# A change to a kernel

A Trainium2 kernel in Tile for eight cores. Each change is traced through the code before it is run; then its result is given, and at the end why.

## The inputs

From the reference program:

~~~python
D_MODEL = 1024
BATCH = 1
SEQ = 256
DEPTH = 4
HEAD_DIM = 64
N_HEADS = D_MODEL // HEAD_DIM
SWA_KV_HEADS = max(1, N_HEADS // 8)
N_MIXERS = 3
SB_BLOCK = 128
MOBA_BLOCK = 256
MOBA_TOPK = 3
MOBA_QCHUNK = 16
SWA_WINDOW = 128
ROPE_THETA = 10000.0
D_FF = -(-8 * D_MODEL // (3 * 256)) * 256
EPS = 1e-6
kernel_name = "hybrid_sb_moba_swa_adaln_trunk"
_drawn_inputs = setup_float32
def setup_float32(seed: int = 0) -> dict:
    key = jax.random.key(0)
    ks = jax.random.split(key, 20)
    d = D_MODEL
    hd = N_HEADS * HEAD_DIM
    n_sb, n_moba, n_swa = (DEPTH + 2) // 3, (DEPTH + 1) // 3, DEPTH // 3
    def nrm(k, shape, scale):
        return jax.random.normal(k, shape, jnp.float32) * scale
    return {
        "x": nrm(ks[0], (BATCH, SEQ, d), 1.0),
        "c": nrm(ks[1], (BATCH, d), 1.0),
        "ada_w": nrm(ks[2], (DEPTH, d, 6 * d), 0.5 * d ** -0.5),
        "ada_b": nrm(ks[3], (DEPTH, 6 * d), 0.02),
        "norm_gain": 1.0 + nrm(ks[4], (DEPTH, 2, d), 0.02),
        "ffn_w_gate": nrm(ks[5], (DEPTH, d, D_FF), d ** -0.5),
        "ffn_w_up": nrm(ks[6], (DEPTH, d, D_FF), d ** -0.5),
        "ffn_w_down": nrm(ks[7], (DEPTH, D_FF, d), D_FF ** -0.5),
        "sb_w_in": nrm(ks[8], (n_sb, d, 3 * hd), d ** -0.5),
        "sb_w_out": nrm(ks[9], (n_sb, hd, d), hd ** -0.5),
        "moba_w_in": nrm(ks[10], (n_moba, d, 3 * hd), d ** -0.5),
        "moba_qk_gain": 1.0 + nrm(ks[11], (n_moba, 2, HEAD_DIM), 0.02),
        "moba_w_out": nrm(ks[12], (n_moba, hd, d), hd ** -0.5),
        "swa_w_in": nrm(ks[13], (n_swa, d, (N_HEADS + 2 * SWA_KV_HEADS) * HEAD_DIM), d ** -0.5),
        "swa_qk_gain": 1.0 + nrm(ks[14], (n_swa, 2, HEAD_DIM), 0.02),
        "swa_sinks": nrm(ks[15], (n_swa, N_HEADS), 0.5),
        "swa_w_out": nrm(ks[16], (n_swa, hd, d), hd ** -0.5),
    }
def setup_float32(seed=0):
    import zlib
    import numpy as np
    out = dict(_drawn_inputs(seed))
    spreads = {}
    factors = {'norm_gain': 4.028, 'moba_qk_gain': 8.0, 'swa_qk_gain': 8.0, 'swa_sinks': 200.0}
    for name, (base, spread) in spreads.items():
        noise = np.random.default_rng([zlib.crc32(name.encode()), seed]).standard_normal(out[name].shape)
        drawn = base * np.exp(spread * noise) if base else spread * noise
        out[name] = __import__('jax').numpy.asarray(drawn.astype(out[name].dtype))
    for name, factor in factors.items():
        out[name] = (out[name] * factor).astype(out[name].dtype)
    return out
def setup_inputs():
    return {k: jnp.asarray(v).astype(jnp.bfloat16) for k, v in setup_float32(0).items()}
~~~

## The kernel

This version passes the check below.

~~~python
import numpy as np
import concourse.bass as bass
from concourse import mybir
F32 = mybir.dt.float32
F16 = mybir.dt.float16
BF = mybir.dt.bfloat16
I32 = mybir.dt.int32
A = mybir.AluOpType
AF = mybir.ActivationFunctionType
ALL = ("core_a", "core_b", "hbm")
RG = [list(range(8))]
L = 4
EPS = 1e-6
NEG = -1e30
KIND = ["sb", "moba", "swa", "sb"]
def input_shard_spec():
    return {
        "ada_w": (None, None, ALL),
        "ada_b": (None, ALL),
        "ffn_w_gate": (None, None, ALL),
        "ffn_w_up": (None, None, ALL),
        "ffn_w_down": (None, ALL, None),
        "sb_w_out": (None, ALL, None),
        "moba_w_out": (None, ALL, None),
        "swa_w_out": (None, ALL, None),
        "swa_sinks": (None, ALL),
    }
def _tables():
    p = np.arange(128)
    ident = np.eye(128, dtype=np.float32)
    blk = np.where((p[:, None] // 64) == np.arange(2)[None, :], 16.0, 0.0).astype(np.float32)
    perm = np.where(p[:, None] == (p[None, :] ^ 32), 1.0, 0.0).astype(np.float32)
    d = p % 64
    inv = (1.0 / (np.float32(10000.0) ** (np.arange(0, 64, 2, dtype=np.float32) / np.float32(64)))).astype(np.float32)
    ang = (np.arange(256, dtype=np.float32)[None, :] * inv[d % 32][:, None]).astype(np.float32)
    cos = np.cos(ang).astype(np.float32)
    sin = (np.sin(ang) * np.where(d < 32, -1.0, 1.0)[:, None]).astype(np.float32)
    first = ident
    second = np.concatenate([perm, cos, sin, blk], 1)
    neg = np.float32(NEG)
    qk_strict = np.where(p[None, :] < p[:, None], 0, neg)
    qk_causal = np.where(p[None, :] <= p[:, None], 0, neg)
    qk_prev = np.where(p[None, :] > p[:, None], 0, neg)
    masks = np.concatenate([qk_strict, qk_prev, qk_causal], 1).astype(np.float32)
    return first, second, masks
def kernel(tc, ins, outs):
    nc = tc.nc
    from contextlib import ExitStack
    with ExitStack() as es:
        Trunk(tc, nc, ins, outs[0], es).run()
ORDER = ""
def op(engine, us, then=0.15, chain=True, need=(), at=()):
    return engine, us, then, chain, (need,) if isinstance(need, str) else need, at
def schedule(streams, fill, marks, order):
    free = {"P": 1.2}
    live = {i: [0.0, g, next(g), []] for i, g in enumerate(streams)}
    def ready(e):
        at = [e[3][k] for k in e[2][5]]
        return max((at or [e[0]]) + [marks[m] for m in e[2][4]])
    def start(e):
        return max(ready(e), free.get(e[2][0], 0.0))
    picks = iter(order)
    while live:
        i = next(picks, None)
        if i is None:
            able = [i for i, e in live.items() if all(m in marks for m in e[2][4])]
            i = min(able, key=lambda i: (start(live[i]), i))
        i = int(i)
        e = live[i]
        engine, us, then, chain, _, _ = e[2]
        idle, t = free.get(engine, 0.0), start(e)
        if engine == "P" and i < 2 and t - idle > FILL_MIN:
            fill(int((t - idle - FILL_SLACK) / FILL_US))
        free[engine] = t + us
        e[3].append(t + us + then)
        if chain:
            e[0] = max(e[0], t + us + then)
        try:
            e[2] = e[1].send(len(e[3]) - 1)
            while isinstance(e[2], str):
                name, _, late = e[2].partition("@")
                marks[name] = e[0] + float(late or 0)
                e[2] = next(e[1])
        except StopIteration:
            del live[i]
FILL_US = 0.135
FILL_MIN = 0.5
FILL_SLACK = 0.3
QUAD = (7.091405209067359, -3.3344031195074244, 4.997372877061841)
CUBE = (10.20238086349761, -4.20187921757607, 7.000817927935437, -6.993052927619673)
class Trunk:
    def __init__(self, tc, nc, ins, out, es):
        self.tc, self.nc, self.ins, self.out, self.es = tc, nc, ins, out, es
        self.const = es.enter_context(tc.sbuf_pool(name="const", bufs=1))
        self.wpool = es.enter_context(tc.sbuf_pool(name="wpool", bufs=1))
        self.adap = es.enter_context(tc.sbuf_pool(name="adap", bufs=2))
        self.workp = es.enter_context(tc.sbuf_pool(name="work", bufs=1))
        self.psum = [es.enter_context(tc.psum_pool(name=f"psum{s}", bufs=4 - s)) for s in range(2)]
        mpool = es.enter_context(tc.psum_pool(name="mpsum", bufs=1))
        self.misc = mpool.tile([128, 256], F32, name="misc")
        self.ada = [None] * L
        self.win = [None] * L
        self.wo = [None] * L
        self.wg = [None] * L
        self.wu = [None] * L
        self.wd = [None] * L
    def ps(self, s, shape, dt, name):
        return self.psum[s].tile(shape, dt, tag=f"ps{s}", name=name)
    def work(self, s, shape, dt, name):
        return self.workp.tile(shape, dt, tag=f"{name}{s}", name=name)
    def c(self, shape, dt, name):
        return self.const.tile(shape, dt, name=name)
    def piece(self, dst, src, hold=True):
        if hold:
            self.nc.gpsimd.memset(dst[(slice(0, 1),) * len(dst.shape)], 0.0)
        self.nc.sync.dma_start(out=dst, in_=src)
    def ada_pieces(self, l, parts=4):
        self.ada[l] = self.adap.tile([128, 8, 768], BF, tag="ada", name=f"ada{l}")
        src = self.ins["ada_w"][l].rearrange("(k p) n -> p k n", p=128)
        n = 8 // parts
        return [(self.ada[l][:, n * i : n * i + n, :], src[:, n * i : n * i + n, :]) for i in range(parts)]
    def qk_pieces(self, l):
        w = self.win[l] = self.wpool.tile([128, 8, 384], BF, name=f"win{l}")
        kind, pid = KIND[l], self.pid
        src = self.ins[kind + "_w_in"][l // 3].rearrange("(k p) n -> p k n", p=128)
        out = [(w[:, :, 0:128], src[:, :, bass.ds(pid * 128, 128)])]
        if kind == "swa":
            out += [(w[:, :, 128 + 64 * h : 192 + 64 * h], src[:, :, bass.ds(self.gid * 64 + 1024, 64)]) for h in range(2)]
        else:
            out.append((w[:, :, 128:256], src[:, :, bass.ds(pid * 128 + 1024, 128)]))
        return out
    def v_pieces(self, l):
        w = self.win[l]
        kind = KIND[l]
        src = self.ins[kind + "_w_in"][l // 3].rearrange("(k p) n -> p k n", p=128)
        if kind == "swa":
            out = [(w[:, :, 256 + 64 * h : 320 + 64 * h], src[:, :, bass.ds(self.gid * 64 + 1152, 64)]) for h in range(2)]
        else:
            out = [(w[:, :, 256:384], src[:, :, bass.ds(self.pid * 128 + 2048, 128)])]
        self.wo[l] = self.wpool.tile([128, 1024], BF, name=f"wo{l}")
        return out + [(self.wo[l][:], self.ins[kind + "_w_out"][l // 3])]
    def up_pieces(self, l):
        out = []
        self.wg[l], self.wu[l], _ = self.ffn_buf[l % 2]
        for t, nm in ((self.wg[l], "ffn_w_gate"), (self.wu[l], "ffn_w_up")):
            src = self.ins[nm][l].rearrange("(k p) n -> p k n", p=128)
            out += [(t[:, 4 * i : 4 * i + 4, 0:352], src[:, 4 * i : 4 * i + 4, :]) for i in range(2)]
        return out
    def down_pieces(self, l):
        t = self.wd[l] = self.ffn_buf[l % 2][2]
        src = self.ins["ffn_w_down"]
        return [(t[:, i, :], src[l, 128 * i : 128 * i + 128, :]) for i in range(2)] + [(t[0:96, 2, :], src[l, 256:352, :])]
    def loader(self):
        def load(pieces, mark, need=()):
            for p in pieces:
                n = p[0].shape[-1]
                us = 128 * p[0].free_size() * 2 / 360e3 * (2 if n <= 128 else 1.06 if n < 512 else 1) + 0.03
                h = yield op("G", 0.06, 1.05, need=need)
                self.piece(*p)
                yield op("Q", us, -1.0, at=(h,))
            yield mark + "@2.0"
        for l in range(L):
            if l:
                yield from load(self.qk_pieces(l), f"qk{l}")
            vs = self.v_pieces(l)
            yield from load(vs[:-1], f"v{l}", () if l else ("first",))
            yield from load(vs[-1:], f"out{l}")
            if l == 0:
                self.nc.gpsimd.dma_start(out=self.masks[:], in_=self.masks_d[:, :])
                h = yield op("G", 0.06, 1.05)
                self.small_loads()
                yield op("Q", 1.0, -1.0, at=(h,))
                yield "small@2.0"
            f = (f"ffn{l - 2}0", f"ffn{l - 2}1") if l > 1 else ()
            yield from load(self.up_pieces(l), f"up{l}", f)
            yield from load(self.down_pieces(l), f"down{l}", f)
            if l + 1 < L:
                if l:
                    yield op("Q", 0.0, 0.0, need=f"mod{l - 1}" if l > 1 else ())
                yield from load(self.ada_pieces(l + 1, 8), f"ada{l + 1}")
    def small_loads(self):
        nc, ins, c = self.nc, self.ins, self.c
        self.second = second = c([128, 642], F32, "second")
        self.piece(second[:], self.second_d[:, :])
        self.perm = second[:, 0:128]
        self.cosT = second[:, 128:384]
        self.sinT = second[:, 384:640]
        self.blk = c([128, 2], F16, "blk")
    def setup(self):
        nc, ins, c = self.nc, self.ins, self.c
        first_np, second_np, masks_np = _tables()
        first_d = nc.inline_tensor(first_np, name="tab_first")
        self.second_d = nc.inline_tensor(second_np, name="tab_second")
        self.masks_d = nc.inline_tensor(masks_np, name="tab_masks")
        c8 = c([8, 128], BF, "c8")
        nc.sync.dma_start(out=c8[:], in_=ins["c"][0].rearrange("(a b) -> a b", a=8))
        ppid = nc.gpsimd.partition_id()
        xin = self.xin = c([32, 1024], BF, "xin")
        for s in range(2):
            nc.gpsimd.dma_start(out=xin[16 * s : 16 * s + 16, :], in_=ins["x"][0, bass.ds(ppid * 16 + 128 * s, 16), :])
        self.ident_t = c([128, 128], F32, "ident")
        ident = self.ident = self.ident_t[:]
        adab = c([24, 128], BF, "adab")
        gain = c([64, 128], BF, "gain")
        ada = iter(self.ada_pieces(0))
        self.piece(*next(ada), hold=False)
        nc.sync.dma_start(out=self.ident_t[:], in_=first_d[:, :])
        self.piece(*next(ada), hold=False)
        nc.sync.dma_start(out=adab[:], in_=ins["ada_b"][:, :].rearrange("l (j p) -> (l j) p", p=128))
        self.piece(*next(ada), hold=False)
        nc.sync.dma_start(out=gain[:], in_=ins["norm_gain"][:, :, :].rearrange("l n (c p) -> (l n c) p", p=128))
        self.piece(*next(ada), hold=False)
        self.pid = nc.sync.partition_id()
        self.gid = self.pid // 4
        qk = self.qk_pieces(0)
        self.piece(*qk[0], hold=False)
        k_dst, k_src = qk[1]
        self.piece(k_dst[:, 0:4, :], k_src[:, 0:4, :], hold=False)
        self.late_k = [(k_dst[:, 4:8, :], k_src[:, 4:8, :])]
        self.warm = c([128, 256], BF, "warm")
        nc.vector.memset(self.warm[:], 1.0)
        ident16 = self.ident16 = c([128, 128], F16, "ident16")
        identb = self.identb = c([128, 128], BF, "identb")
        onesb = self.onesb = c([128, 128], BF, "onesb")
        nc.vector.memset(onesb[:], 1.0 / 1024)
        self.epsm = c([128, 2, 128], BF, "epsm")
        nc.vector.memset(self.epsm[:], 0.0)
        for a, q in enumerate((QUAD, CUBE)):
            left = np.float32(EPS * q[0])
            for row in range(3):
                top = np.float32((left.view(np.uint32) + np.uint32(0x8000) & np.uint32(0xFFFF0000)).view(np.float32))
                nc.vector.memset(self.epsm[32 * row : 32 * row + 1, a, :], float(top))
                left = np.float32(left - top)
        self.ones16 = c([128, 16], BF, "ones16")
        nc.vector.memset(self.ones16[:], 1.0)
        ce = c([8, 128], F32, "ce")
        nc.scalar.activation(ce[:], c8[:], AF.Tanh, scale=0.5)
        nc.vector.tensor_scalar(ce[:], ce[:], 0.5, 0.5, A.mult, A.add)
        nc.vector.tensor_tensor(ce[:], ce[:], c8[:], A.mult)
        pc = self.ps(0, [128, 8], F32, "pc")
        nc.tensor.transpose(pc[:], ce[:], ident[0:8, 0:8])
        cc2 = self.cc2 = c([128, 8, 2], F16, "cc2")
        nc.vector.tensor_copy(cc2[:, :, 0], pc[:])
        nc.vector.tensor_tensor(cc2[:, :, 1], pc[:], cc2[:, :, 0], A.subtract)
        gr = self.gr = c([8, 64], BF, "gr")
        for a, nm in enumerate(("moba_qk_gain", "swa_qk_gain")):
            nc.sync.dma_start(out=gr[4 * a : 4 * a + 2, :], in_=ins[nm][0])
            for u in range(2):
                nc.sync.dma_start(
                    out=gr[4 * a + 2 : 4 * a + 4, 32 * u : 32 * u + 32], in_=ins[nm][0, :, 32 - 32 * u : 64 - 32 * u]
                )
        sinkb = self.sinkb = c([128, 2], BF, "sinkb")
        nc.sync.dma_start(out=sinkb[:], in_=ins["swa_sinks"][:, :].to_broadcast([128, 2]))
        masks = self.masks = c([128, 384], BF, "masks")
        self.zero1 = c([128, 1], F32, "zero1")
        nc.vector.memset(self.zero1[:], 0.0)
        self.sk, self.qz, self.vz = [], [], []
        for s in range(2):
            t = c([128, 2, 128 * (s + 1) + 1], F32, f"sk{s}")
            nc.gpsimd.memset(t[:], 1.0)
            self.sk.append(t)
            t = c([128, 2, 128], F32, f"qz{s}")
            nc.gpsimd.memset(t[:], 0.0)
            self.qz.append(t)
            t = c([128, 2, 192], F16, f"vz{s}")
            nc.gpsimd.memset(t[:], 0.0)
            self.vz.append(t)
        self.kT = c([128, 256], F32, "kT")
        self.ffn_buf = []
        for b in range(2):
            w = [c([128, 8, 384], BF, f"wg{b}"), c([128, 8, 384], BF, f"wu{b}"), c([128, 3, 1024], BF, f"wd{b}")]
            self.ffn_buf.append(w)
            for t in w[:2]:
                nc.gpsimd.memset(t[:, :, 352:384], 0.0)
            nc.gpsimd.memset(w[2][96:128, 2, :], 0.0)
        def two(nm, shape, dt):
            return [c(shape, dt, f"{nm}{s}") for s in range(2)]
        self.hgA = two("hgA", [128, 8, 8, 16], F16)
        self.hgL = two("hgL", [128, 8, 8, 16], F16)
        self.hgF = two("hgF", [128, 8, 8, 16], F16)
        self.rsA = [two(f"rsA{s}", [128, 8, 64], F16) for s in range(2)]
        self.rsF = [two(f"rsF{s}", [128, 8, 64], F16) for s in range(2)]
        self.modall = [c([128, 8, 6], F32, f"mod{l}") for l in range(L)]
        shared = [t[:] for t in (*self.hgA, *self.hgL, *self.hgF, *sum(self.rsA + self.rsF, []), *self.modall)]
        self.cc = self.es.enter_context(self.tc.collective(replica_groups=RG, shared_outs=shared, sems=60))
        self.sem_i = 0
        self.mod = [c([128, 6, 8], F32, f"modl{l}") for l in range(L)]
        self.G = [c([128, 2, 8], F32, f"G{l}") for l in range(L)]
        self.mym = [c([128, 6], F32, f"mym{l}") for l in range(L)]
        nc.vector.tensor_copy(identb[:], ident)
        nc.vector.tensor_copy(ident16[:], ident)
        pt = self.ps(0, [128, 24], BF, "pt")
        nc.tensor.transpose(pt[:], adab[:], identb[0:24, 0:24])
        self.adabT = c([128, 24], F32, "adabT")
        nc.vector.tensor_copy(self.adabT[:], pt[:])
        pm = self.ps(0, [128, 6, 2], F32, "pm")
        self.matvec_rows(pm, 0, range(0, 4))
        self.own_tokens()
        gens, rsts = [], []
        for s in range(2):
            sq = self.work(s, [128, 128], BF, "sq")
            nc.scalar.activation(sq[:], self.xo[s][:], AF.Square, scale=QUAD[0] ** 0.5)
            pms = self.mean_square(s, sq)
            rst = self.work(s, [128, 16], F32, "rst")
            rsts.append((rst, *self.root_tiles(s, 16, "rq")))
            gens.append(self.rsqrt(pms, *rsts[s][1:], QUAD))
        self.matvec_rows(pm, 0, range(4, 6))
        pg = self.ps(1, [128, 64], BF, "pg")
        nc.tensor.transpose(pg[:], gain[:], identb[0:64, 0:64])
        self.gainT = c([128, 64], F32, "gainT")
        self.matvec_rows(pm, 0, range(6, 8))
        for _ in zip(*gens):
            pass
        for g in gens:
            next(g, None)
        nc.vector.tensor_copy(self.gainT[:], pg[:])
        self.mod_send(0, pm, self.late_k[0][0])
        self.xr = []
        for s, (rst, y, _, p) in enumerate(rsts):
            nc.vector.scalar_tensor_tensor(rst[:], p[:], QUAD[2], y[:], A.add, A.mult)
            xr = self.work(s, [128, 8, 16], F32, "xg")
            nc.vector.tensor_tensor(
                xr[:], self.xo[s][:].rearrange("p (c t) -> p c t", c=8),
                rst[:].unsqueeze(1).to_broadcast([128, 8, 16]), A.mult,
            )
            self.xr.append(xr)
        self.mod_finish(0, (0,))
    def first_send(self, s):
        nc = self.nc
        xr = self.xr[s]
        h = yield op("D", 0.2)
        nc.vector.tensor_tensor(xr[:], xr[:], self.bc_t(self.G[0][:, 0, :]), A.mult)
        h16 = self.work(s, [128, 8, 16], F16, "h16")
        sh = self.bc_t(self.modall[0][:].rearrange("p r j -> p (r j)")[:, 0:8])
        h = yield op("D", 0.2)
        nc.vector.tensor_tensor(h16[:], xr[:], sh, A.add)
        yield from self.send(self.hgA[s][:], h16[:], False, at=(h,), repeat="R p c t -> S p R c t")
        if s == 0:
            yield "first"
        l16 = self.work(s, [128, 8, 16], F16, "l16")
        h = yield op("D", 0.2, at=(h,))
        nc.vector.tensor_tensor(xr[:], xr[:], sh, A.add)
        h = yield op("D", 0.2)
        nc.vector.tensor_tensor(l16[:], xr[:], h16[:], A.subtract)
        yield from self.send(self.hgL[s][:], l16[:], repeat="R p c t -> S p R c t")
    def send(self, dst, src, chain=True, us=0.75, at=(), **kw):
        h = yield op("G", 0.35, 0.15, chain, at=at)
        self.exchange(dst, src, **kw)
        return (yield op("Q", us, 0.4, chain, at=(h,)))
    def own_tokens(self):
        nc = self.nc
        self.xo = [self.c([128, 128], F32, f"xo{s}") for s in range(2)]
        pxt = self.ps(0, [128, 8, 32], BF, "pxo")
        for i in range(8):
            nc.tensor.transpose(pxt[:, i, :], self.xin[:, 128 * i : 128 * i + 128], self.identb[0:32, 0:32])
        for s in range(2):
            nc.vector.tensor_copy(
                self.xo[s][:].rearrange("p (c t) -> p c t", c=8), pxt[:, :, 16 * s : 16 * s + 16]
            )
    def rope_setup(self):
        nc = self.nc
        gr2 = self.c([8, 2, 64], BF, "gr2")
        self.rope = {}
        yield op("D", 0.1, 0.1, False, need="small")
        nc.vector.tensor_copy(self.blk[:], self.second[:, 640:642])
        yield op("D", 0.1, need="small")
        nc.vector.tensor_copy(gr2[:], self.gr[:].unsqueeze(1).to_broadcast([8, 2, 64]))
        pgr = self.ps(1, [128, 8], BF, "pgr")
        yield op("P", 0.03, 0.2)
        nc.tensor.transpose(pgr[:], gr2[:].rearrange("p h d -> p (h d)"), self.identb[0:8, 0:8])
        gT = self.c([128, 8], F32, "gT")
        yield op("D", 0.1, 0.2)
        nc.vector.tensor_copy(gT[:], pgr[:])
        self.nsink = self.c([128, 2], F32, "nsink")
        yield op("D", 0.1, 0.2)
        nc.vector.tensor_scalar(self.nsink[:], self.sinkb[:], -1.0, None, A.mult)
        for a, kind in enumerate(("moba", "swa")):
            rc = self.c([128, 2, 256], F32, f"rc{a}")
            rs_ = self.c([128, 2, 256], F32, f"rs{a}")
            for i in range(2):
                sc = 0.125 if i == 0 else 1.0
                yield op("G", 0.45, 0.4, need="small")
                nc.gpsimd.tensor_scalar(rc[:, i, :], self.second[:, 128:384], gT[:, 4 * a + i : 4 * a + i + 1], sc, A.mult, A.mult)
                yield op("G", 0.45, 0.4)
                nc.gpsimd.tensor_scalar(rs_[:, i, :], self.second[:, 384:640], gT[:, 4 * a + 2 + i : 4 * a + 3 + i], sc, A.mult, A.mult)
            self.rope[kind] = (rc, rs_)
    def exchange(self, dst, src, **kw):
        sem = self.cc.sems[self.sem_i]
        self.sem_i += 1
        inc = self.cc.remote_dma_broadcast_einops(dst, src, remote_sem=sem, **kw)
        self.cc.wait_inc(sem, inc, acquire=[dst])
    def mod_matvec(self, l):
        pm = self.ps(0, [128, 6, 2], F32, "pm")
        self.matvec_rows(pm, l, range(8))
        return pm
    def matvec_rows(self, pm, l, rows):
        for k in rows:
            for j in range(6):
                self.nc.tensor.matmul(
                    pm[:, j, :], lhsT=self.ada[l][:, k, 128 * j : 128 * j + 128], rhs=self.cc2[:, k, :],
                    start=k == 0 and j == 0, stop=k == 7, skip_group_check=True,
                )
    def mod_send(self, l, pm, hold=None):
        dst = self.mym[l][:]
        self.nc.vector.tensor_tensor(dst, pm[:, :, 0], self.adabT[:, 6 * l : 6 * l + 6], A.add)
        if hold is not None:
            self.nc.vector.tensor_copy(hold[0:1, 0, 0:1], dst[0:1, 0:1])
            self.nc.sync.dma_start(out=hold, in_=self.late_k[0][1])
        self.nc.vector.tensor_tensor(dst, dst, pm[:, :, 1], A.add)
        self.exchange(self.modall[l][:], dst, repeat="R p j -> S p R j")
    def mod_finish(self, l, parts=(0, 1)):
        nc, mod = self.nc, self.mod[l]
        src = self.modall[l][:].rearrange("p r j -> p (r j)").rearrange("p (v c) -> p v c", c=8)
        for n in range(2):
            if n in parts:
                nc.vector.scalar_tensor_tensor(
                    self.G[l][:, n, :], src[:, 3 * n + 1, :], 1.0,
                    self.gainT[:, 16 * l + 8 * n : 16 * l + 8 * n + 8], A.add, A.mult,
                )
        if 1 in parts:
            nc.vector.tensor_copy(mod[:], src)
            nc.vector.tensor_scalar(mod[:, 5, :], mod[:, 5, :], 0.5, None, A.mult)
    def root_tiles(self, s, n, nm):
        return [self.work(s, [128, n], F32, nm + a) for a in ("y", "r", "p")]
    def rsqrt(self, a, y, r, p, poly):
        nc = self.nc
        yield op("D", 0.08, 0.12)
        nc.vector.tensor_scalar(
            y[:].bitcast(I32), a.bitcast(I32), -0.5, float(0x5F3759DF - (1 << 31 if len(poly) == 4 else 0)), A.mult, A.add
        )
        yield op("D", 0.08, 0.12)
        nc.vector.tensor_tensor(r[:], y[:], y[:], A.mult)
        yield op("D", 0.08, 0.12)
        nc.vector.tensor_tensor(r[:], r[:], a, A.mult)
        for i, b in enumerate(poly[1:-1]):
            yield op("D", 0.08, 0.12)
            nc.vector.scalar_tensor_tensor(p[:], p[:] if i else r[:], b, r[:], A.add, A.mult)
    def mean_square(self, s, sq):
        pms = self.ps(s, [128, 16], F32, "pms")[:]
        self.add_eps(pms, 0)
        for i in range(8):
            self.nc.tensor.matmul(
                pms, lhsT=self.onesb[:], rhs=sq[:, 16 * i : 16 * i + 16], start=False, stop=i == 7, skip_group_check=True
            )
        return pms
    def add_eps(self, dst, a):
        self.nc.tensor.matmul(
            dst, lhsT=self.epsm[:, a, :], rhs=self.ones16[:, 0 : dst.shape[-1]], start=True, stop=False, skip_group_check=True
        )
    def bc_t(self, ap8):
        return ap8.unsqueeze(2).to_broadcast([128, 8, 16])
    def norm_send(self, l, n, s, dst, squares, mark=None):
        nc = self.nc
        x3 = self.xo[s][:].rearrange("p (c t) -> p c t", c=8)
        sq, hs = squares
        xg = self.work(s, [128, 8, 16], F32, "xg")
        hg = yield op("G", 0.36, 0.12, False, f"mod{l}" if l and n == 0 else ())
        nc.gpsimd.tensor_tensor(xg[:], x3, self.bc_t(self.G[l][:, n, :]), A.mult)
        yield op("P", 0.25, 0.2, at=hs)
        pms = self.mean_square(s, sq)
        y, r, p = self.root_tiles(s, 16, "rq")
        for i, o in enumerate(self.rsqrt(pms, y, r, p, QUAD)):
            h = yield o
            if i == 0:
                hy = h
            if i == 1:
                hg = yield op("G", 0.36, 0.14, False, at=(hy, hg))
                nc.gpsimd.tensor_tensor(xg[:], xg[:], y[:].unsqueeze(1).to_broadcast([128, 8, 16]), A.mult)
        yield op("D", 0.2, at=(h, hg))
        nc.vector.scalar_tensor_tensor(xg[:], p[:].unsqueeze(1).to_broadcast([128, 8, 16]), QUAD[2], xg[:], A.add, A.mult)
        h16 = self.work(s, [128, 8, 16], F16, "h16")
        yield op("D", 0.2)
        nc.vector.tensor_tensor(h16[:], xg[:], self.bc_t(self.mod[l][:, 3 * n, :]), A.add)
        if mark:
            yield mark
        yield from self.send(dst[:], h16[:], repeat="R p c t -> S p R c t")
    def residual(self, l, n, s, rs, hq):
        nc = self.nc
        x, t = self.xo[s], self.work(s, [128, 128], F32, "rt")
        sq = self.work(s, [128, 128], BF, "sq")
        hs = []
        for b in range(2):
            pr = self.ps(s, [128, 64], F32, f"pr")
            f = slice(64 * b, 64 * b + 64)
            h = yield op("P", 0.27, 0.2, at=(hq[b],))
            for r in range(8):
                nc.tensor.matmul(pr[:], lhsT=self.ident16[:], rhs=rs[b][:, r, :], start=r == 0, stop=r == 7, skip_group_check=True)
            h = yield op("D", 0.14, 0.13, at=(h,))
            nc.vector.tensor_tensor(
                t[:, f].rearrange("p (c t) -> p c t", c=4), pr[:].rearrange("p (c t) -> p c t", c=4),
                self.mod[l][:, 3 * n + 2, 4 * b : 4 * b + 4].unsqueeze(2).to_broadcast([128, 4, 16]), A.mult,
            )
            h = yield op("D", 0.14, 0.15, at=(h,))
            nc.vector.tensor_tensor(x[:, f], x[:, f], t[:, f], A.add)
            if n == 1 and l + 1 == L:
                yield from self.store(s, b, h)
            else:
                hs.append((yield op("A", 0.14, 0.16, False, at=(h,))))
                nc.scalar.activation(sq[:, f], x[:, f], AF.Square, scale=QUAD[0] ** 0.5)
        return sq, tuple(hs)
    def store(self, s, b, at):
        nc = self.nc
        pf = self.ps(s, [16, 512], F32, "pf")
        h = yield op("P", 0.3, 0.2, False, at=(at,))
        for i in range(4):
            j = 4 * b + i
            nc.tensor.transpose(pf[:, 128 * i : 128 * i + 128], self.xo[s][:, 16 * j : 16 * j + 16], self.ident)
        o16 = self.work(s, [16, 512], BF, f"ob{b}")
        h = yield op("A", 0.48, 0.15, False, at=(h,))
        nc.scalar.copy(o16[:], pf[:])
        dst = self.rsA[s][b][:].rearrange("p r f -> p (r f)").bitcast(BF)
        yield from self.send(dst, o16[:], at=(h,), us=0.38, repeat="R p f -> S (R p) f")
        nc.sync.dma_start(out=self.out[0, 128 * s : 128 * s + 128, 512 * b : 512 * b + 512], in_=dst)
    def send_partial(self, s, mms, dst, mark):
        nc = self.nc
        y16 = [self.work(s, [128, 8, 4, 16], F16, f"y16{b}") for b in range(2)]
        py = [self.ps(s, [128, 4, 128], F32, "py") for _ in range(2)]
        n = len(mms)
        hp, hq = {}, []
        for k, (mm, at) in enumerate(mms):
            for b in range(2):
                hp[b] = yield op("P", 0.28, 0.2, False, at=at)
                for i in range(4):
                    mm(4 * b + i, py[b][:, i, :], k == 0 and i == 0, k == n - 1)
        for b in range(2):
            o = y16[b][:].rearrange("p S c t -> p c S t")
            i_ = py[b][:].rearrange("p c (S t) -> p c S t", S=8)
            h = yield op("A", 0.48, 0.1, b == 1, at=(hp[b],))
            nc.scalar.copy(o, i_)
            if b:
                yield mark
            src = y16[b][:].rearrange("p S c t -> p S (c t)")
            hq.append((yield from self.send(dst[b][:], src, b == 1, 0.38, (h,), rearrange="R p S f -> S p R f")))
        return hq
    def project(self, l, s, i, hs, dst, hk=None):
        n = 8 * len(hs)
        h = yield op(
            "P", 0.068 * n, 0.2 if i else 0.0, i < 2, (f"qk{l}",) if i < 2 else (f"v{l}",), at=() if i < 2 else (hk,)
        )
        for m in range(n):
            self.nc.tensor.matmul(
                dst, lhsT=self.win[l][:, m % 8, 128 * i : 128 * i + 128], rhs=hs[m // 8][:, :, m % 8, :],
                start=m == 0, stop=m == n - 1,
            )
        return h
    def q_k(self, l, s):
        hs = [self.hgA[s]] if l else [self.hgA[s], self.hgL[s]]
        pq = self.ps(s, [128, 2, 128], F32, "pq")
        yield from self.project(l, s, 0, hs, pq[:, 0, :])
        hk = yield from self.project(l, s, 1, hs, pq[:, 1, :])
        return pq, hk
    def v_(self, l, s, hk):
        pqv = self.ps(s, [128, 128], F32, "pqv")
        hv = yield from self.project(l, s, 2, [self.hgA[s]], pqv[:], hk)
        return pqv, hv
    def put_v(self, pqv, s, hv):
        nc = self.nc
        v16 = self.work(s, [128, 128], F16, "v16")
        h = yield op("A", 0.16, 0.18, False, at=(hv,))
        nc.scalar.copy(v16[:], pqv[:])
        pv = self.ps(s, [128, 128], F16, "pv")
        h = yield op("P", 0.07, 0.2, False, at=(h,))
        nc.tensor.transpose(pv[:], v16[:], self.ident16[:])
        h = yield op("A", 0.16, 0.18, False, at=(h,))
        nc.scalar.copy(self.vz[s][:, :, 0:64], pv[:].rearrange("p (h d) -> p h d", h=2))
        return h
    def weigh_values(self, l, s, p16, diag, at, hv):
        nc = self.nc
        nb = s + 1
        a16 = self.work(s, [128, 2, nb, 128], F16, "a16")
        ha = []
        for h in range(2):
            pa = self.ps(s, [128, nb, 128], F32, "pa")
            t = yield op("P", 0.1 * nb, 0.2, False, at=at[h])
            for b in range(nb):
                nc.tensor.matmul(pa[:, b, :], lhsT=p16[:, h, 128 * b : 128 * b + 128], rhs=diag[h], start=True, stop=True)
            ha.append((yield op("A", 0.16 if s == 0 else 0.26, 0.17, at=(t,))))
            nc.scalar.copy(a16[:, h, :, :], pa[:])
        po = self.ps(s, [128, 128], F32, "po")
        terms = [(b, h) for h in range(2) for b in range(nb)]
        yield op("P", 0.13 * nb, 0.2, need=(f"v{l}0", f"out{l}"), at=(*ha, hv))
        for i, (b, h) in enumerate(terms):
            v = self.vz[b][:].rearrange("p a b -> p (a b)")[:, 128 * h : 128 * h + 128]
            nc.tensor.matmul(po[:], lhsT=v, rhs=a16[:, h, b, :], start=i == 0, stop=i == len(terms) - 1)
        o16 = self.work(s, [128, 128], F16, "o16")
        t = yield op("A", 0.16, 0.17)
        nc.scalar.copy(o16[:], po[:])
        def mm(c, dst, start, stop):
            nc.tensor.matmul(dst, lhsT=self.wo[l][:, 128 * c : 128 * c + 128], rhs=o16[:], start=start, stop=stop, skip_group_check=True)
        return (yield from self.send_partial(s, [(mm, (t,))], self.rsA[s], f"wo{l}{s}"))
    def scores(self, l, s, hq, hk, band):
        nc, qz, kT = self.nc, self.qz[s], self.kT
        nk = 128 * (s + 1)
        pz, hz = [], []
        if s == 0:
            yield f"kv{l}"
        m0, m1 = band
        for h in range(2):
            z = self.ps(s, [128, nk], F32, "pz")
            hz.append((yield op("P", 0.35 if s == 0 else 0.6, 0.2, False, need=f"kv{l}" if s else (), at=(hq[h], hk))))
            nc.tensor.matmul(z[:], lhsT=qz[:, h, :], rhs=kT[:, 0:nk], start=True, stop=False, skip_group_check=True)
            nc.tensor.matmul(z[:, nk - (m1 - m0) : nk], lhsT=self.identb[:], rhs=self.masks[:, m0:m1], start=False, stop=True, skip_group_check=True)
            pz.append(z)
        return pz, hz
    def attn_sb(self, l, s):
        nc, qz, kT = self.nc, self.qz[s], self.kT
        pq, hk = yield from self.q_k(l, s)
        if l:
            pqv, hv = yield from self.v_(l, s, hk)
        hkt = yield op("D", 0.2, 0.15, at=(hk,))
        nc.vector.tensor_copy(kT[:, 128 * s : 128 * s + 128], pq[:, 1, :])
        hq = []
        for h in range(2):
            hq.append((yield op("A", 0.16, 0.17, False, at=(hk,))))
            nc.scalar.mul(qz[64 * h : 64 * h + 64, h, :], pq[64 * h : 64 * h + 64, 0, :], 0.125)
        nk = 128 * (s + 1)
        pz, hz = yield from self.scores(l, s, hq, hkt, (0, 128))
        if l == 0:
            pqv, hv = yield from self.v_(l, s, hk)
        keep = self.work(s, [128, 2, nk], F32, "e")
        p16 = self.work(s, [128, 2, nk], F16, "p16")
        sk = self.sk[s]
        hh = []
        for h in range(2):
            hh.append((yield op("A", 0.17 if s == 0 else 0.27, 0.15, at=(hz[h],))))
            nc.scalar.activation(keep[:, h, :], pz[h][:], AF.Tanh, scale=0.5)
        hv = yield from self.put_v(pqv, s, hv)
        yield f"v{l}{s}"
        for h in range(2):
            hh[h] = yield op("D", 0.14 if s == 0 else 0.2, 0.13, at=(hh[h],))
            nc.vector.tensor_scalar(keep[:, h, :], keep[:, h, :], -0.5, 0.5, A.mult, A.add)
        for h in range(2):
            hh[h] = yield op("D", 0.33 if s == 0 else 0.6, 0.13, at=(hh[h],))
            nc.vector.tensor_tensor_scan(
                sk[:, h, 0:nk][:, ::-1], keep[:, h, :][:, ::-1], self.zero1[:].to_broadcast([128, nk]),
                1.0, A.mult, A.add,
            )
            if h == 0:
                hh[0] = yield op("G", 0.36 if s == 0 else 0.68, 0.18, at=(hh[0],))
                nc.gpsimd.tensor_tensor(p16[:, 0, :], sk[:, 0, 1 : nk + 1], sk[:, 0, 0:nk], A.subtract)
        hh[1] = yield op("D", 0.2 if s == 0 else 0.33, 0.15, at=(hh[1],))
        nc.vector.tensor_tensor(p16[:, 1, :], sk[:, 1, 1 : nk + 1], sk[:, 1, 0:nk], A.subtract)
        return (yield from self.weigh_values(l, s, p16, [self.ident16[:]] * 2, [(hh[0],), (hh[1],)], hv))
    def attn_soft(self, l, s):
        nc, qz, kT = self.nc, self.qz[s], self.kT
        swa = KIND[l] == "swa"
        tk = slice(128 * s, 128 * s + 128)
        pq, hk = yield from self.q_k(l, s)
        pqv, hv = yield from self.v_(l, s, hk)
        sq2 = self.work(s, [128, 2, 128], F16, "sq2")
        t = yield op("A", 0.26, 0.17, need="rope", at=(hk,))
        nc.scalar.activation(sq2[:], pq[:], AF.Square, scale=CUBE[0] ** 0.5 / 32)
        raw = self.work(s, [128, 2, 128], F32, "raw")
        hr = yield op("A", 0.26, 0.17, False, at=(hk,))
        nc.scalar.copy(raw[:], pq[:])
        pss = self.ps(s, [128, 4], F32, "pss")[:]
        yield op("P", 0.2, 0.2, at=(t,))
        self.add_eps(pss, 1)
        for i in range(2):
            nc.tensor.matmul(pss[:, 2 * i : 2 * i + 2], lhsT=sq2[:, i, :], rhs=self.blk[:], start=False, stop=True, skip_group_check=True)
        ropec, ropes = self.rope[KIND[l]]
        t1 = self.work(s, [128, 2, 128], F32, "t1")
        ht1 = yield op("G", 0.68, 0.13, False, at=(hr,))
        nc.gpsimd.tensor_tensor(t1[:], raw[:], ropec[:, :, tk], A.mult)
        prm = self.ps(s, [128, 2, 128], F32, "prm")
        hm = yield op("P", 0.53, 0.2, False, at=(hr,))
        nc.tensor.matmul(prm[:], lhsT=self.perm, rhs=raw[:], start=True, stop=True)
        t2 = self.work(s, [128, 2, 128], F32, "t2")
        rq = self.work(s, [128, 2], F32, "rq2")
        rk = self.work(s, [128, 2, 64], F32, "rk")
        y, r, p = self.root_tiles(s, 4, "r4")
        for i, o in enumerate(self.rsqrt(pss, y, r, p, CUBE)):
            hp = yield o
            if i == 2:
                ht2 = yield op("D", 0.33, 0.13, False, at=(hm,))
                nc.vector.tensor_tensor(t2[:], prm[:], ropes[:, :, tk], A.mult)
            if i == 3:
                ht1 = yield op("G", 0.41, 0.13, False, at=(ht1, ht2))
                nc.gpsimd.tensor_tensor(t1[:, 1, :], t1[:, 1, :], t2[:, 1, :], A.add)
        t = yield op("D", 0.2, 0.15, at=(hp,))
        nc.vector.scalar_tensor_tensor(
            rk[:], p[:, 2:4].unsqueeze(2).to_broadcast([128, 2, 64]), CUBE[3],
            y[:, 2:4].unsqueeze(2).to_broadcast([128, 2, 64]), A.add, A.mult,
        )
        hq = []
        for h in range(2):
            hp_ = slice(64 * h, 64 * h + 64)
            hq.append((yield op("D", 0.2, 0.15, False, at=(ht2, ht1))))
            nc.vector.tensor_tensor(qz[hp_, h, :], t1[hp_, 0, :], t2[hp_, 0, :], A.add)
        hv = yield from self.put_v(pqv, s, hv)
        yield f"v{l}{s}"
        prk = self.ps(s, [128, 128], F32, "prk")
        t = yield op("P", 0.27, 0.2, at=(t,))
        nc.tensor.matmul(prk[:], lhsT=rk[:].rearrange("p h d -> p (h d)"), rhs=self.ident, start=True, stop=True)
        hkt = yield op("D", 0.2, 0.16, at=(t, ht1))
        nc.vector.tensor_tensor(kT[:, tk], t1[:, 1, :], prk[:], A.mult)
        yield op("D", 0.08, 0.12, False, at=(hp,))
        nc.vector.scalar_tensor_tensor(rq[:], p[:, 0:2], CUBE[3], y[:, 0:2], A.add, A.mult)
        nk = 128 * (s + 1)
        pz, hz = yield from self.scores(l, s, hq, hkt, (128, 384) if s == 1 and swa else (256, 384))
        m = self.work(s, [128, 2], F32, "m")
        nm = self.work(s, [128, 2], F32, "nm")
        e = self.work(s, [128, 2, nk], F16, "p16")
        sm = self.work(s, [128, 2], F32, "sm")
        for h in range(2):
            c = slice(h, h + 1)
            t = yield op("D", 0.2 if s == 0 else 0.33, 0.13, at=(hz[h],))
            nc.vector.tensor_reduce(m[:, c], pz[h][:], mybir.AxisListType.X, A.max)
            t = yield op("D", 0.08, 0.14, at=(t,))
            nc.vector.scalar_tensor_tensor(nm[:, c], m[:, c], -1.0, rq[:, c], A.mult, A.mult)
            if swa:
                t = yield op("D", 0.08, 0.14, at=(t,))
                nc.vector.tensor_tensor(nm[:, c], nm[:, c], self.nsink[:, c], A.min)
            hn = t
            t = yield op("A", 0.44 if s == 0 else 0.54, 0.12, at=(t,))
            nc.scalar.activation(e[:, h, :], pz[h][:], AF.Exp, scale=rq[:, c], bias=nm[:, c], accum_out=sm[:, c])
        if swa:
            es_ = self.work(s, [128, 2], F32, "es")
            h = yield op("D", 0.08, 0.14, False, at=(hn,))
            nc.vector.tensor_tensor(es_[:], nm[:], self.nsink[:], A.subtract)
            h = yield op("A", 0.1, 0.12, False, at=(h,))
            nc.scalar.activation(es_[:], es_[:], AF.Exp)
            t = yield op("D", 0.08, 0.13, at=(h, t))
            nc.vector.tensor_tensor(sm[:], sm[:], es_[:], A.add)
        t = yield op("D", 0.08, 0.13, at=(t,))
        nc.vector.reciprocal(sm[:], sm[:])
        dg = self.work(s, [128, 2, 128], F16, "dg")
        h0 = yield op("D", 0.16, 0.15, at=(t,))
        nc.vector.tensor_scalar(dg[:, 0, :], self.ident16[:], sm[:, 0:1], None, A.mult)
        h1 = yield op("A", 0.18, 0.18, at=(t,))
        nc.scalar.mul(dg[:, 1, :], self.ident16[:], sm[:, 1:2])
        return (yield from self.weigh_values(l, s, e, [dg[:, 0, :], dg[:, 1, :]], [(h0,), (h1,)], hv))
    def ffn(self, l, s):
        nc, h = self.nc, self.hgF[s]
        pgu = [self.ps(s, [128, 2, 128], F32, "pgu") for _ in range(3)]
        act = self.work(s, [128, 384], F16, "act")
        e = self.work(s, [128, 384], F32, "fe")
        ha = []
        for i in range(3):
            f = slice(128 * i, 128 * i + 128)
            pg, pu = (pgu[i][:, u, :] for u in range(2))
            yield op("P", 0.55, 0.0, need=(f"up{l}", f"down{l}"))
            for j in range(8):
                nc.tensor.matmul(pg, lhsT=self.wg[l][:, j, f], rhs=h[:, :, j, :], start=j == 0, stop=j == 7, skip_group_check=True)
            t = yield op("P", 0.55, 0.2, False)
            for j in range(8):
                nc.tensor.matmul(pu, lhsT=self.wu[l][:, j, f], rhs=h[:, :, j, :], start=j == 0, stop=j == 7, skip_group_check=True)
            ha.append(t)
        for i in range(3):
            f = slice(128 * i, 128 * i + 128)
            pg, pu = (pgu[i][:, u, :] for u in range(2))
            t = yield op("A", 0.16, 0.15, False, at=(ha[i],))
            nc.scalar.activation(e[:, f], pg, AF.Tanh, scale=0.5)
            t = yield op("D", 0.2, 0.13, False, at=(t,))
            nc.vector.scalar_tensor_tensor(e[:, f], e[:, f], 1.0, pg, A.add, A.mult)
            ha[i] = yield op("D", 0.2, 0.16, False, at=(t,))
            nc.vector.tensor_tensor(act[:, f], e[:, f], pu, A.mult)
        def mm(k):
            def one(c, dst, start, stop):
                nc.tensor.matmul(
                    dst, lhsT=self.wd[l][:, k, 128 * c : 128 * c + 128], rhs=act[:, 128 * k : 128 * k + 128],
                    start=start, stop=stop, skip_group_check=True,
                )
            return one
        return (yield from self.send_partial(s, [(mm(k), (ha[k],)) for k in range(3)], self.rsF[s], f"ffn{l}{s}"))
    def modulation(self):
        yield op("D", 0.5, need="v0")
        self.mod_finish(0, (1,))
        yield from self.rope_setup()
        yield "rope"
        for l in range(1, L):
            yield op("P", 1.25, 0.2, need=(f"hF{l - 1}", f"ada{l}"))
            pm = self.mod_matvec(l)
            yield op("D", 0.3, 0.15)
            self.mod_send(l, pm)
            yield op("Q", 0.1)
            yield op("D", 0.4, need=f"ffn{l - 1}0")
            self.mod_finish(l)
            yield f"mod{l}"
    def stream(self, s):
        squares = None
        for l in range(L):
            yield from (self.norm_send(l, 0, s, self.hgA[s], squares) if l else self.first_send(s))
            hq = yield from (self.attn_sb(l, s) if KIND[l] == "sb" else self.attn_soft(l, s))
            squares = yield from self.residual(l, 0, s, self.rsA[s], hq)
            yield from self.norm_send(l, 1, s, self.hgF[s], squares, None if s else f"hF{l}")
            hq = yield from self.ffn(l, s)
            squares = yield from self.residual(l, 1, s, self.rsF[s], hq)
    def run(self):
        E = mybir.EngineType
        with self.tc.manual_schedule(engines={E.PE, E.Activation, E.DVE, E.Pool, E.SP}):
            self.setup()
            schedule([self.stream(0), self.stream(1), self.modulation(), self.loader()], self.fill, {"qk0": 1.6}, ORDER)
    def fill(self, n):
        for _ in range(n):
            self.nc.tensor.matmul(
                self.misc[:], lhsT=self.warm[:, 0:128], rhs=self.warm[:], start=True, stop=True, skip_group_check=True
            )
~~~

## The check

Each version is built for the chip and then run in the instruction-level simulator with its race detector on. The run must end, and the outputs must be finite and agree with the reference within bounds. A version can fail by a data race, a semaphore race, a deadlock, NaN or inf, wrong values, a read of memory that it has not written, or a refusal by the build. The simulator fills memory that was never written with NaN and refuses most reads of bytes that still belong to an earlier tile. Tile gives a tile its slot at its first write; tiles of one tag take their slots in the order in which the code first writes them, while other ready work may be reordered; a deadlock over slots is found when the kernel is built.

## Change 1, to the kernel above

~~~diff
--- before.py
+++ after.py
@@ -1,3 +1,4 @@
+import ml_dtypes
 import numpy as np
 import concourse.bass as bass
 from concourse import mybir
@@ -166,7 +167,6 @@
             yield from load(vs[:-1], f"v{l}", () if l else ("first",))
             yield from load(vs[-1:], f"out{l}")
             if l == 0:
-                self.nc.gpsimd.dma_start(out=self.masks[:], in_=self.masks_d[:, :])
                 h = yield op("G", 0.06, 1.05)
                 self.small_loads()
                 yield op("Q", 1.0, -1.0, at=(h,))
@@ -191,7 +191,7 @@
         first_np, second_np, masks_np = _tables()
         first_d = nc.inline_tensor(first_np, name="tab_first")
         self.second_d = nc.inline_tensor(second_np, name="tab_second")
-        self.masks_d = nc.inline_tensor(masks_np, name="tab_masks")
+        masks_d = nc.inline_tensor(masks_np.astype(ml_dtypes.bfloat16), name="tab_masks")
         c8 = c([8, 128], BF, "c8")
         nc.sync.dma_start(out=c8[:], in_=ins["c"][0].rearrange("(a b) -> a b", a=8))
         ppid = nc.gpsimd.partition_id()
@@ -252,6 +252,7 @@
         sinkb = self.sinkb = c([128, 2], BF, "sinkb")
         nc.sync.dma_start(out=sinkb[:], in_=ins["swa_sinks"][:, :].to_broadcast([128, 2]))
         masks = self.masks = c([128, 384], BF, "masks")
+        nc.sync.dma_start(out=masks[:], in_=masks_d[:, :])
         self.zero1 = c([128, 1], F32, "zero1")
         nc.vector.memset(self.zero1[:], 0.0)
         self.sk, self.qz, self.vz = [], [], []
@@ -334,15 +335,9 @@
         sh = self.bc_t(self.modall[0][:].rearrange("p r j -> p (r j)")[:, 0:8])
         h = yield op("D", 0.2)
         nc.vector.tensor_tensor(h16[:], xr[:], sh, A.add)
-        yield from self.send(self.hgA[s][:], h16[:], False, at=(h,), repeat="R p c t -> S p R c t")
+        yield from self.send(self.hgA[s][:], h16[:], at=(h,), repeat="R p c t -> S p R c t")
         if s == 0:
             yield "first"
-        l16 = self.work(s, [128, 8, 16], F16, "l16")
-        h = yield op("D", 0.2, at=(h,))
-        nc.vector.tensor_tensor(xr[:], xr[:], sh, A.add)
-        h = yield op("D", 0.2)
-        nc.vector.tensor_tensor(l16[:], xr[:], h16[:], A.subtract)
-        yield from self.send(self.hgL[s][:], l16[:], repeat="R p c t -> S p R c t")
     def send(self, dst, src, chain=True, us=0.75, at=(), **kw):
         h = yield op("G", 0.35, 0.15, chain, at=at)
         self.exchange(dst, src, **kw)
@@ -544,7 +539,7 @@
             )
         return h
     def q_k(self, l, s):
-        hs = [self.hgA[s]] if l else [self.hgA[s], self.hgL[s]]
+        hs = [self.hgA[s]]
         pq = self.ps(s, [128, 2, 128], F32, "pq")
         yield from self.project(l, s, 0, hs, pq[:, 0, :])
         hk = yield from self.project(l, s, 1, hs, pq[:, 1, :])
~~~

### Trace

1. The diff, hunk by hunk.
 - `import ml_dtypes` is added.
 - The loader loses the `gpsimd` DMA of `masks`.
 - The table becomes a local `masks_d` in bfloat16.
 - `setup` gains `nc.sync.dma_start(out=masks[:], in_=masks_d[:, :])` after `masks` is created as `[128, 384]` BF.
 - `first_send` sends `hgA` with the default `chain=True`, and loses `l16`, two vector ops and the `hgL` send.
 - `q_k` uses `[self.hgA[s]]` for every layer, so layer 0 projects with 8 matmuls instead of 16.

2. Masks: dtype and engine. The old source was float32 and the destination BF, a cast; the Trainium skill's DMA page ties a cast during DMA to GpSimd. The new source is bfloat16 by `masks_np.astype(ml_dtypes.bfloat16)`, so a plain copy on `sync` is allowed. Shapes are `[128, 384]` on both sides. The values are 0 and -1e30; bfloat16 has float32's exponent range, so -1e30 stays finite. The old cast gave the same bytes up to rounding of one huge constant.

3. Masks: who writes before the first read? The reader is `rhs=self.masks[:, m0:m1]` in `scores`, under the streams. The DMA is now issued in `setup()`, which ends before `schedule(...)`. Tile therefore sees the write first and puts a wait on the matmul. Is `self.masks_d` still named anywhere? The only use was the deleted loader line. The new DMA waits on no compute, and precedes the held `late_k` DMA on the `sync` queue, so it adds no cycle there.

4. The removed low half: are there leftover readers? `hgL` was read only by `q_k`, through `hs`. With `hs = [self.hgA[s]]`, `project` has `n = 8`: m = 0 has `start=True` and reads column block 0, m = 4 reads block 4, m = 7 has `stop=True`. The index `hs[m // 8]` is always 0. The group opens and closes properly for `pq[:, 0, :]` and again for `pq[:, 1, :]`. The two use disjoint columns of one bank, and the second begins after the first is finished, so its `first_mm` bit clear harms no later accumulation. `hgL` remains in `shared` without being written or read; no printed line requires each shared output to be used.

5. Semaphores. `exchange` takes `self.cc.sems[self.sem_i]` and advances. Before: 4 modulation sends, 4 first sends, 14 norm sends, 32 partial sends and 4 stores, 58 of `sems=60`. After: 56. Each send still has its own semaphore, and the wait uses the returned `inc`. The numbering follows the Python emission order, identical on all cores, so each sender and receiver agree. The removed sends take their `wait_inc` with them, and the remaining `hgA` wait acquires its own destination. No increment is shared.

6. Could a source buffer be overwritten too early? `h16` has one slot per stream, and is written again in `norm_send` after layer 0's attention. That write depends on data returned after the exchange, and Tile tracks the old tile's DMA read as one of its accessors. `xr` uses the `xg` tag; its last reader is now the `h16` add, and the next `xg` write comes later. No missing order appears.

7. The emission order changes: `first` is marked after a chained send, and the stream reaches `q_k` earlier. Does some read get emitted before its writer? `modulation` waits for `v0`, then writes `mod[0]`. `residual` for layer 0 reads `mod[0]` only after `weigh_values`, which needs `v00` and `out0`; `out0` follows `v0` in the loader, and several ops lie between. `scores` for s = 1 needs `kv0`, so `kT[:, 0:128]` is emitted first. Layer 0's `v_` needs mark `v0`, which needs `first`, which stream 0 emits before its projection, so no mark cycle forms.

8. Could slots deadlock? For tag `ps1` with 3 buffers, layer 0 writes `pq`, `pz`, `pz`, `pqv`. The readers of `pq` are emitted before the `pz` tiles. If `pgr` falls after both `pz` tiles, it takes the `pq` slot and `pqv` takes the first `pz` slot, whose reader is the `Tanh` on ScalarE. Its data needs only the score matmuls, already earlier on the TensorE queue, so a cycle is unlikely. Tag `ps0` has 4 buffers and more room. Space shrinks by `l16`, 256 bytes per partition per stream.

9. Numbers: what did the low half supply? The deleted lines recompute the sum in F32 in `xr` and send `xr - h16`, so layer 0's q and k used about twice F16's 11 significant bits. Now q and k come from h rounded to F16, with a typical relative error near 2e-4. `norm_gain` is scaled by 4.028, so h has size about 4, and with weights scaled by `d ** -0.5` q and k are also about 4. A score is a sum of 64 products of about 16 to 20, times 0.125: spread about 20. The score error is then about 20 * 2e-4 * 1.4, or 6e-3.

10. Where does that go? In layer 0 each weight is a difference of products of `keep`, so contested weights move by about half a percent. That enters the residual. Layer 1 has `moba_qk_gain` near 8 on both sides, so its scores have a spread near 64, and a relative shift of 1e-3 in its input moves scores by some hundredths. Layer 1's own F16 rounding moves them by about 0.02, so the new error is a few times larger than what the later layers already make. Layer 2 has the same gains and amplifies again. A token whose two best keys are close changes its output visibly.

11. Does anything bring the precision back? `v_` always used only `hgA`, and layers 1 to 3 always sent a single F16. The layer 0 split was the only one on h, at the start of the chain through every sharp softmax. No printed line restores it. The bounds themselves are not printed, so the size cannot be compared exactly.

12. Weighing. Order, semaphores, slots, dtype and mask initialization all close. The riskiest new access is the `sync` mask load, closed by its matching bfloat16 types and its place in `setup`. What stays open is accuracy: layer 0's scores lose their low half under gains that amplify the loss. The forecast leans narrowly towards finite but wrong values, with passing nearly as likely.

Verdict before the run: it gives wrong values (chance of passing: 45 in 100).

### Result

The version passed the check.

## Why change 1 passed

A near version read memory that it had not written, or went out of bounds:

~~~text
concourse.bass_interp.WorkerFailure: Worker process crashed during simulation: 1 (exit code 1), 2 (exit code 1), 4 (exit code 1), 5 (exit code 1), 6 (exit code 1), 7 (exit code 1), 8 (exit code 1)
Worker 1 raised RuntimeError: Attempt to read data for sbuf tensor masks_175 (id: 23) accessed memory that's uninitialized
(The other workers' errors are in this exception's `raised`, and on stderr.)
~~~

From that version to this one:

~~~diff
--- before.py
+++ after.py
@@ -1,2 +1,3 @@
+import ml_dtypes
 import numpy as np
 import concourse.bass as bass
@@ -167,5 +168,4 @@
             yield from load(vs[-1:], f"out{l}")
             if l == 0:
-                self.nc.gpsimd.dma_start(out=self.masks[:], in_=self.masks_d[:, :])
                 h = yield op("G", 0.06, 1.05)
                 self.small_loads()
@@ -192,5 +192,5 @@
         first_d = nc.inline_tensor(first_np, name="tab_first")
         self.second_d = nc.inline_tensor(second_np, name="tab_second")
-        self.masks_d = nc.inline_tensor(masks_np, name="tab_masks")
+        masks_d = nc.inline_tensor(masks_np.astype(ml_dtypes.bfloat16), name="tab_masks")
         c8 = c([8, 128], BF, "c8")
         nc.sync.dma_start(out=c8[:], in_=ins["c"][0].rearrange("(a b) -> a b", a=8))
@@ -253,4 +253,5 @@
         nc.sync.dma_start(out=sinkb[:], in_=ins["swa_sinks"][:, :].to_broadcast([128, 2]))
         masks = self.masks = c([128, 384], BF, "masks")
+        nc.sync.dma_start(out=masks[:], in_=masks_d[:, :])
         self.zero1 = c([128, 1], F32, "zero1")
         nc.vector.memset(self.zero1[:], 0.0)
~~~

The place that could break is the first read of `masks`. Dropping the low half changes the emission order that `schedule` picks. Stream 0 loses a send, two vector ops and 16 of its 32 layer-0 q/k matmuls, so `scores` comes sooner. The now chained `hgA` send also puts `first` later, and with it the loader's v0 piece and everything after it.

The near version kept `self.nc.gpsimd.dma_start(out=self.masks[:], ...)` in the loader, after `out0`. The score op carries no `need` on it: `need=f"kv{l}" if s else ()`. The message says `masks_175` was read uninitialized. `rhs=self.masks[:, m0:m1]` is its only reader. It is a layer-0 score matmul: the soft layers wait for `rope`, behind `small`, which is marked after the DMA, and layer 3 follows them. Emitted ahead of the DMA, it has no earlier write to depend on. In the original kernel only the picked order protected this read.

Here `nc.sync.dma_start(out=masks[:], in_=masks_d[:, :])` stands in `setup()`, emitted before any stream. The rule, from code and message: a read depends on the write of its data only if that write is emitted earlier. The bfloat16 table makes this a plain copy; the Trainium skill's DMA page reserves casts for GpSimd. The run also shows that single-F16 `h` in layer 0 stays within the bounds.

On a chip. No chip run of this version is shown, and a pass in the simulator leaves that open.

The trace in hindsight. Step 10 went wrong, and step 12 rested its forecast on it. Step 10 says the new error is "a few times larger than what the later layers already make" and that a token with close keys "changes its output visibly". Neither was derived: the half-percent weight change became an input shift of 1e-3 by assumption, and no bound was available to call it too large.

The printed code pointed the other way. `hs = [self.hgA[s]] if l else ...` already fed layers 1 to 3 one F16 `h`, in layers 1 and 2 through the sharper `moba` and `swa` softmaxes, in the passing kernel. Step 9's own score error of 6e-3 is below step 10's 0.02 for layer 1.

Step 3 found the right line for `masks`. Step 7 tested emission order for `mod[0]`, `kT` and `v0`, but did not ask whether the old loader position would still have come first, so the purpose of the move went unseen. The count of 58 sends falling to 56 is right.

To carry over. When a change shortens a stream in a kernel whose emission order comes from a timing model, check each load emitted by another stream for a mark that its first reader needs, or a place before the scheduling starts. When a low-order term is dropped, compare its error with rounding that the passing kernel already accepts elsewhere.
